# A change to a kernel

A Trainium2 kernel in Tile. Each change is traced through the code before it is run; then its result is given, and at the end why.

## The inputs

From the reference program:

~~~python
D_MODEL = 1024
BATCH = 1
SEQ = 512
DEPTH = 1
D_MIX = D_MODEL
CONV_CH = D_MIX // 2
CONV_WIDTH = 31
FOX_HEADS = 8
FOX_HEAD_DIM = 64
FOX_WIDTH = FOX_HEADS * FOX_HEAD_DIM
Q_BLOCK = 128
N_MEM = 256
MEM_HEADS = 4
MEM_HEAD_DIM = 128
MEM_INNER = MEM_HEADS * MEM_HEAD_DIM
D_FF = 4 * D_MODEL
EPS = 1e-6
NEG_INF = -1e30
IN_COLS = 2 * CONV_CH + 3 * FOX_WIDTH + FOX_HEADS
DEPTH_2 = 2
N_MIXERS = 2
N_MLA_LAYERS = (DEPTH_2 + 1) // N_MIXERS
N_HYENA_LAYERS = DEPTH_2 // N_MIXERS
MLA_HEADS = 8
QK_NOPE_DIM = 128
QK_ROPE_DIM = 64
V_HEAD_DIM = 128
Q_LORA_RANK = 384
KV_LORA_RANK = 256
MLA_IN_DIM = Q_LORA_RANK + KV_LORA_RANK + QK_ROPE_DIM
ROPE_THETA = 10000.0
HYENA_ORDER = 2
HYENA_EMB_DIM = 33
HYENA_FILTER_WIDTH = 64
HYENA_FAST_DECAY = 0.3
HYENA_SLOW_DECAY = 1.5
HYENA_TARGET = 1e-2
SHORT_CONV_WIDTH = 3
D_FF_2 = 2816
FFN_CONV_WIDTH = 3
NORM_EPS = 1e-5
RMS_EPS = 1e-6
DEEPNORM_ALPHA = (2.0 * DEPTH_2) ** 0.25
DEEPNORM_BETA = (8.0 * DEPTH_2) ** -0.25
def setup_inputs(seed=0):
    out = dict(first_inputs(seed))
    for name, value in second_inputs(seed + 1).items():
        if name != "x":
            out[name + "_2"] = value
    return out
def setup_inputs(seed=0):
    import zlib
    import numpy as np
    out = dict(_drawn_inputs(seed))
    spreads = {}
    factors = {'mla_g_q_2': 8.0,
     'mla_g_kv_2': 8.0,
     'hy_freq_2': 4.566,
     'hy_d_bias_2': 4.884,
     'ln1_b_2': 2.675}
    for name, (base, spread) in spreads.items():
        noise = np.random.default_rng([zlib.crc32(name.encode()), seed]).standard_normal(out[name].shape)
        drawn = base * np.exp(spread * noise) if base else spread * noise
        out[name] = __import__('jax').numpy.asarray(drawn.astype(out[name].dtype))
    for name, factor in factors.items():
        out[name] = (out[name] * factor).astype(out[name].dtype)
    return out
~~~

## The kernel

This version passes the check below. Parts that the changes do not touch are left out, as marked.

~~~python
import math
from contextlib import ExitStack
import numpy as np
import concourse.bass as bass
import concourse.tile as tile
from concourse import mybir
from concourse._compat import with_exitstack
import concourse._compat as _compat
def _warn_once_fixed(msg, *args, **kwargs):
    kwargs.pop("level", None)
    pass
_compat.warn_once_per_call_stack = _warn_once_fixed
# ... lines 13 to 19 left out
R32 = mybir.dt.float32r
I32 = mybir.dt.int32
AF = mybir.ActivationFunctionType
OP = mybir.AluOpType
AX = mybir.AxisListType
D = 1024
T = 512
NT = 4
# ... lines 28 to 30 left out
class Act:
    def __init__(self, quads=None, pairs=None):
        self.quads, self.pairs = quads, pairs
    def part(self, j, k, a, b):
        if self.pairs is not None:
            return self.pairs[k // 2][:, j, k % 2, a:b]
        return self.quads[j][k // 4][:, k % 4, a:b]
    def hi(self, k, a=0, b=T):
        return self.part(0, k, a, b)
    def lo(self, k, a=0, b=T):
        return self.part(1, k, a, b)
class Kernel:
    def __init__(self, ctx, tc, ins, out, stop=None):
# ... lines 44 to 53 stand in the diff
        ctx.enter_context(tc.manual_schedule())
        self.n = 0
        self.units, self.groups = [], []
        self.nu = self.nl = self.live = 0
# ... lines 58 to 64 stand in the diff
    def S(self, shape, dt=R32):
        return self.p_S.tile(list(shape), dt, name=self.nm("S"), tag="S")
    def T4(self, shape=(128, 1024), dt=F32):
        return self.p_T4.tile(list(shape), dt, name=self.nm("T4"), tag="T4")
    def T2(self, shape=(128, 512), dt=F32):
        return self.p_T2.tile(list(shape), dt, name=self.nm("T2"), tag="T2")
    def sm(self, shape=(128, 8), dt=F32):
        return self.p_sm.tile(list(shape), dt, name=self.nm("sm"), tag="sm")
    def ps(self, shape=(128, 512)):
        return self.p_ps.tile(list(shape), F32, name=self.nm("ps"), tag="ps")
    def one(self, shape, dt=F32):
        return self.p_one.tile(list(shape), dt, name=self.nm("one"))
    def dram(self, shape, dt=F32):
        return self.p_dr.tile(list(shape), dt, name=self.nm("dram"))
    def hi(self, out, in_, scale=1.0):
        self.nc.scalar.activation(out, in_, AF.Copy, scale=scale)
    def lo(self, out, in_, hi, eng=None):
        (eng or self.nc.vector).tensor_tensor(out, in_, hi.bitcast(F32), op=OP.subtract)
    def split(self, hi, lo, in_):
        self.hi(hi, in_)
        self.lo(lo, in_, hi)
    def group(self, loads, units):
        g = dict(loads=loads, n=len(units))
        for key, view in units:
            self.units.append((key, len(self.groups), view))
        self.groups.append(g)
# ... lines 91 to 95 left out
            st = self.p_st.tile([128, 2048], F32, name=self.nm("st"), tag="st")
# ... lines 97 to 106 left out
    def prep(self):
        key, gi, view = self.units[self.nu]
        self.load_ahead()
        src, shape = view(self.groups[gi]["st"])
# ... lines 111 to 121 left out
    def pump(self, n=1):
        for _ in range(n):
            if self.nu < len(self.units) and self.live < self.wmax:
                self.prep()
# ... lines 126 to 129 left out
    def done(self, *keys):
        for k in keys:
            del self.wt[k]
            self.live -= 1
    def fill(self, n=1):
        for _ in range(n):
            while self.fillers:
                try:
                    next(self.fillers[0])
                    break
                except StopIteration:
                    self.fillers.pop(0)
# ... lines 142 to 147 stand in the diff
            view = lambda u: lambda st: (st[:, :K * 256].rearrange("p (k c) -> p k c", k=K)[:, :, u * 128:(u + 1) * 128], (K, 128))
            self.group([(0, K * 256, (K, 256), src)], [((name, m + u), view(u)) for u in range(2)])
    def g_rows(self, name, w, k0, nk, c0=0, nc_=1024):
        per = 1024 // nc_
        wr = w.rearrange("(k p) c -> p k c", p=128)
        for k in range(k0, k0 + nk, 2 * per):
            src = wr[:, k:k + 2 * per, c0:c0 + nc_]
            view = lambda u: lambda st: (st[:, u * 1024:(u + 1) * 1024], (1024,))
            self.group([(0, 2048, (2 * per, nc_), src)], [((name, (k - k0) // per + u), view(u)) for u in range(2)])
    def mm3(self, ps, a, b, start, stop):
        mm = self.nc.tensor.matmul
        mm(ps, a[0], b[0], start=start, stop=False)
        mm(ps, a[0], b[1], start=False, stop=False)
        mm(ps, a[1], b[0], start=False, stop=stop)
# ... lines 162 to 164 left out
    def fm(self, keys, act, K=8, mid=None, split=False, n=T, w=None, base=0):
# ... lines 166 to 184 left out
    def transpose(self, out, in_):
        self.nc.tensor.transpose(out, in_, self.ident[:in_.shape[0], :in_.shape[0]])
# ... lines 187 to 200 left out
        return Act(quads=[[self.S([128, 4, T]) for _ in range(2)] for _ in range(2)])
    def to_act(self, act, t, src, n=T):
# ... lines 203 to 254 left out
        st = self.sm((128, 2, 6))
# ... lines 256 to 276 left out
    def columns(self, rows):
        n = sum(r.shape[0] for r in rows)
        t = self.T2((128, 128))
        i = 0
        for r in rows:
            self.nc.gpsimd.dma_start(t[i:i + r.shape[0], :], r)
            i += r.shape[0]
        ps = self.ps()
        self.transpose(ps[:, :n], t[:n, :])
        c = self.one([128, n])
        self.nc.vector.tensor_copy(c, ps[:, :n])
        return c
    def constants(self):
        nc, A = self.nc, self.A
# ... lines 291 to 308 left out
    def mixer(self):
        nc, A, v = self.nc, self.A, self.nc.vector
# ... lines 311 to 314 left out
        hs = []
        for t in range(NT):
            xt = self.T4()
            (nc.scalar if t % 2 else nc.sync).dma_start(xt, x[t * 128:(t + 1) * 128, :])
            r = self.rms([xt], D, self.eps6)
            v.scalar_tensor_tensor(xt, xt, r, gpre[:, 0, :], op0=OP.mult, op1=OP.mult)
            self.to_act(act, t, xt)
            if t >= 1:
                self.pump(1)
# ... lines 324 to 329 stand in the diff
            for j in range(30, -1, -1):
                w = cw[:, j * 4 + c:j * 4 + c + 1]
                s = 30 - j
                if s == 0:
                    v.tensor_scalar(acc[:, c, :], u[:, c, :], w, cv[:, c:c + 1], op0=OP.mult, op1=OP.add)
                else:
                    v.scalar_tensor_tensor(acc[:, c, s:], u[:, c, :T - s], w, acc[:, c, s:], op0=OP.mult, op1=OP.add)
                yield
# ... lines 338 to 370 left out
        for kk in range(8):
            self.mm3(pf[:8, :], (wfs[:, 0, kk * 8:kk * 8 + 8], wfs[:, 1, kk * 8:kk * 8 + 8]), (act.hi(kk), act.lo(kk)), kk == 0, kk == 7)
        vt = [self.S([128, NT, T]) for _ in range(2)]
        self.need(*[("wv", i) for i in range(4)])
        wv = lambda kk, j: tuple(self.wt["wv", kk // 2][:, i, (kk % 2) * 512:(kk % 2 + 1) * 512] for i in range(2))
        for t in range(NT):
            p, = self.tm(t, act, 8, wv, (512,))
            self.split(vt[0][:, t, :], vt[1][:, t, :], p)
            if t == 0:
                ck, sel, cq = self.forget(pf, bf)
# ... lines 381 to 389 stand in the diff
        f, e = self.T2(), self.T2()
        f, e = f[:8, :], e[:8, :]
        v.tensor_scalar(f, pf[:8, :], bf, None, op0=OP.add)
        nc.scalar.activation(e, f, AF.Abs)
        nc.scalar.activation(e, e, AF.Exp, scale=-1.0)
        nc.scalar.activation(e, e, AF.Ln, scale=1.0, bias=1.0)
        v.tensor_scalar(f, f, 0.0, None, op0=OP.min)
        v.tensor_tensor(f, f, e, op=OP.subtract)
        tri = self.T4((128, 896))
        nc.gpsimd.dma_start(tri, A["c_tri"])
        pt = self.ps()
# ... lines 401 to 409 left out
        pq = self.ps()
        for j in range(NT):
            self.transpose(pq[:, j * 8:(j + 1) * 8], cum[:, j * 128:(j + 1) * 128])
        cq = self.one([128, NT, 8])
# ... lines 414 to 417 left out
        for b in (0, 64):
            self.hi(ck[b:b + 8, :], cum)
            self.lo(ck[b + 32:b + 40, :], cum, ck[0:8, :])
        st = self.T4()
        nc.gpsimd.dma_start(st, A["c_sel"])
        self.hi(sel, st)
        mk = self.T2((128, 2, 128))
        nc.gpsimd.dma_start(mk, A["c_mask"])
# ... lines 426 to 432 stand in the diff
        if cq is None:
            v.tensor_scalar(s[:, 2:3], s[:, 0:1], -scale, None, op0=OP.mult)
        else:
            v.tensor_scalar(s[:, 1:2], s[:, 0:1], cq, -1.0, op0=OP.add, op1=OP.mult)
            v.tensor_tensor(s[:, 2:3], s[:, 1:2], cq, op=OP.add)
# ... lines 438 to 455 stand in the diff
                each(i)
    def fox(self, q, k, vt, ck, sel, cq, cat):
        nc, v = self.nc, self.nc.vector
        items = []
        for m in range(4):
            for qp in range(2):
                for s in range(2):
                    items += self.fox_head(m, s, qp, q, k, vt, ck, sel, cq, cat)
        def each(i):
# ... lines 465 to 471 stand in the diff
        rb = slice(64 * s, 64 * s + 40)
        box = {}
        nk = 2 * qp + 2
        def scores(i):
            def f():
                ps = self.ps()
                n = 128 * (i + 1)
                qa = [q[j][r, m, i * 128:(i + 1) * 128] for j in range(2)]
                ka = [k[j][r, m, :n] for j in range(2)]
# ... lines 481 to 487 stand in the diff
                if i % 2 == 0:
                    box["pt"] = self.S([128, 2, 4, 256])
                    nc.gpsimd.memset(box["pt"][:, :, nk - 1, :128].bitcast(F32), 0.0)
                pt = box["pt"]
                c = slice((i % 2) * 128, (i % 2 + 1) * 128)
                ps = self.ps((128, 4, 128))
                for j in range(i + 1):
                    self.transpose(ps[:, j, :], p[:, j * 128:(j + 1) * 128])
                self.split(pt[:, 0, :i + 1, c], pt[:, 1, :i + 1, c], ps[:, :i + 1, :])
            return f
        def value():
            pt = box["pt"]
# ... lines 500 to 503 left out
            hi, lo = [cat.quads[a][1][r, m, qp * 256:(qp + 1) * 256] for a in range(2)]
            self.split(hi, lo, ps[r, :256])
        return [(scores(2 * qp), trans(2 * qp), None), (scores(2 * qp + 1), trans(2 * qp + 1), value)]
    def conv_norm(self, acc, cv, cat):
# ... lines 508 to 520 left out
        nc.scalar.activation(rs, pv, AF.Sqrt, scale=1.0, bias=self.eps6)
        v.reciprocal(rs, rs)
        for c in range(4):
            v.tensor_tensor(acc[:, c, :], acc[:, c, :], rs, op=OP.mult)
            nc.scalar.activation(acc[:, c, :], acc[:, c, :], AF.Silu, scale=cv[:, 4 + c:5 + c], bias=cv[:, 8 + c:9 + c])
            hi, lo = cat.quads[0][0][:, c, :], cat.quads[1][0][:, c, :]
            v.tensor_copy(hi, acc[:, c, :])
            self.lo(lo, acc[:, c, :], hi)
    def memkv_weights(self):
# ... lines 530 to 536 stand in the diff
        for t in range(2):
# ... lines 538 to 549 stand in the diff
            ps = self.ps()
            for k in range(8):
                self.mm3(ps[:, :256], self.cols(("mk", h), k), (mt[0][:, k, :], mt[1][:, k, :]), k == 0, k == 7)
# ... lines 553 to 558 stand in the diff
        for t in range(2):
            ps = self.ps()
            for k in range(8):
                w = self.wt["mv", k // 2]
# ... lines 563 to 570 stand in the diff
        self.g_rows("mo", A["w_mo"], 0, 4)
    def mem(self, act, kT, vT, mid):
        nc, v = self.nc, self.nc.vector
        keys = [("mq", h) for h in range(4)]
        q = [self.S([128, 4, T]) for _ in range(2)]
        pq = self.fm(keys, act, split=True, mid=mid)
        self.done(*keys)
# ... lines 578 to 581 left out
        scale = 128.0 ** -0.5
        items = []
        def head(h):
            box = {}
            def scores(i):
                def f():
                    ps = self.ps()
                    qa = [q[a][:, h, i * 128:(i + 1) * 128] for a in range(2)]
                    self.mm3(ps[:, :256], qa, [kT[:, a, h, :] for a in range(2)], True, True)
                    return self.softmax(ps, 256, scale)
                return f
            def trans(i):
                def f(p):
                    if i == 0:
                        box["pt"] = self.S([128, 2, 2, T])
                    pt = box["pt"]
                    c = slice(i * 128, (i + 1) * 128)
                    ps = self.ps((128, 4, 128))
                    for j in range(2):
                        self.transpose(ps[:, j, :], p[:, j * 128:(j + 1) * 128])
                    self.split(pt[:, 0, :, c], pt[:, 1, :, c], ps[:, :2, :])
                return f
            def value():
                pt = box["pt"]
                ps = self.ps()
                for j in range(2):
                    self.mm3(ps, [vT[:, a, j, h * 128:(h + 1) * 128] for a in range(2)], [pt[:, a, j, :] for a in range(2)], j == 0, j == 1)
                self.split(att.quads[0][0][:, h, :], att.quads[1][0][:, h, :], ps)
# ... lines 610 to 673 stand in the diff
                for j in range(2):
                    d = y[t // 2][:, t % 2, j * 512:(j + 1) * 512]
                    if s == 0:
                        nc.scalar.copy(d, out[j])
# ... lines 678 to 687 stand in the diff
        return self.tail(gemm, lambda t, ps: chain(t, ps, y[t // 2][:, t % 2, :]), act2)
    def ffn_weights(self, l):
        A = self.A
        wu, wd = A["ffn_w_up_2"][l], A["ffn_w_down_2"][l]
        F = 2816
        wr = wu.rearrange("(k p) c -> p k c", p=128)
        self.fsteps = [2, 4, 4, 4, 4, 4]
        def ups(k0, n):
# ... lines 696 to 699 left out
        def dn(k0, n):
            for j in range(k0, k0 + n, 2):
                self.g_rows(f"fd{l}", wd, j, 2)
                self.rekey(2, j)
        k0 = [sum(self.fsteps[:i]) for i in range(len(self.fsteps) + 1)]
        ups(0, self.fsteps[0])
        for s, n in enumerate(self.fsteps):
            if s + 1 < len(self.fsteps):
                ups(k0[s + 1], self.fsteps[s + 1])
            dn(k0[s], n)
    def conv3(self, out, ps, w):
        v = self.nc.vector
        self.nc.scalar.activation(out, ps, AF.Copy, scale=w[1])
        v.scalar_tensor_tensor(out[:, 1:], ps[:, :T - 1], w[0], out[:, 1:], op0=OP.mult, op1=OP.add)
# ... lines 714 to 721 stand in the diff
        hid = {}
        def evac(j, pa, pg):
            a, g = self.T2(), self.T2()
            self.conv3(g, pg, [cw[i][:, 22 + j:23 + j] for i in range(3)])
            nc.scalar.activation(g, g, AF.Silu)
            self.conv3(a, pa, [cw[i][:, j:j + 1] for i in range(3)])
            v.tensor_tensor(a, a, g, op=OP.mult)
            h = hid[j // 2]
            self.split(h[:, 0, j % 2, :], h[:, 1, j % 2, :], a)
            self.pump(2)
            self.fill(1)
        def up(s):
            js = range(k0[s], k0[s + 1])
            for j in js[::2]:
                hid[j // 2] = self.S([128, 2, 2, T])
            for i in range(0, len(js), 2 if s == 0 else 1):
                part = js[i:i + 2] if s == 0 else js[i:i + 1]
# ... lines 739 to 744 stand in the diff
            out = [self.ps(), self.ps()]
            a, b = t * 128, (t + 1) * 128
            h = Act(pairs=hid)
            for k in range(k0[s], k0[s + 1]):
                for j in range(2):
                    self.mm3(out[j], (h.hi(k, a, b), h.lo(k, a, b)), self.row_unit(f"fd{l}")(k, j), k == k0[s], k == k0[s + 1] - 1)
            return out
        up(0)
        last = len(steps) - 1
        for s in range(len(steps)):
            if s < last:
                up(s + 1)
            keys = [(f"fd{l}", k) for k in range(k0[s], k0[s + 1])]
# ... lines 758 to 811 left out
        nc.scalar.activation(tmp, ang, AF.Sin, scale=0.5)
# ... lines 813 to 825 left out
    def mla_weights(self):
        A = self.A
        wr = A["mla_w_in_2"].rearrange("(k p) c -> p k c", p=128)
# ... lines 829 to 847 left out
    def mla(self, act, mid):
        nc, v, A = self.nc, self.nc.vector, self.A
# ... lines 850 to 853 left out
        keys = [("li", k) for k in range(8)]
        self.need(*keys)
        cq = [self.S([128, 4, T]) for _ in range(2)]
# ... lines 857 to 867 left out
        def trans(t, c):
            a, b = t * 128, (t + 1) * 128
            p1, p2 = self.ps((128, 4, 128)), self.ps((128, 4, 128))
# ... lines 871 to 936 left out
        self.wmax = 3
# ... lines 938 to 940 left out
        scale = 192.0 ** -0.5
        items = []
        def head(h):
            box = {}
# ... lines 945 to 947 left out
                def f():
                    if i == 1 and h == 3:
                        values(1)
                    if i == 2 and h < 7:
                        head_in(h + 1)
                    ps = self.ps()
                    o, a, b = qk[h], i * 128, (i + 1) * 128
                    self.mm3(ps, (o[:, 0, a:b], o[:, 1, a:b]), (o[:, 2, :], o[:, 3, :]), True, False)
                    self.mm3(ps, [qr[j][r, h // 2, a:b] for j in range(2)], [cq[j][r, 3, :] for j in range(2)], False, True)
                    return self.softmax(ps, T, scale)
                return f
            def trans_(i):
                def f(p):
                    if i % 2 == 0:
                        box[i // 2] = self.S([128, 2, 4, 256])
                    pt = box[i // 2]
                    c = slice((i % 2) * 128, (i % 2 + 1) * 128)
                    ps = self.ps((128, 4, 128))
                    for j in range(4):
                        self.transpose(ps[:, j, :], p[:, j * 128:(j + 1) * 128])
                    self.split(pt[:, 0, :, c], pt[:, 1, :, c], ps)
                return f
            def value(i):
                def f():
                    pt = box[i // 2]
                    if i == 1 and h % 2 == 0:
                        att[h // 2] = self.S([128, 2, 2, T])
                    if i == 1:
                        box["ps"] = self.ps()
                    ps = box["ps"]
                    c = slice((i // 2) * 256, (i // 2 + 1) * 256)
                    for j in range(4):
                        self.mm3(ps[:, c], [vals[g][a][:, j, hh * 128:(hh + 1) * 128] for a in range(2)], (pt[:, 0, j, :], pt[:, 1, j, :]), j == 0, j == 3)
                    if i == 3:
                        self.split(att[h // 2][:, 0, h % 2, :], att[h // 2][:, 1, h % 2, :], ps)
                return f
# ... lines 984 to 990 stand in the diff
        for j in range(2):
            st = self.T4((128, 4, 256))
            self.nc.gpsimd.dma_start(st, self.A[name][:, j])
            self.split(out[0][:, j], out[1][:, j], st)
        return out
    def filters(self):
        nc, v, A = self.nc, self.nc.vector, self.A
# ... lines 998 to 1005 left out
        F = self.dft("c_fwd")
        yield
        h = z[:33, :]
        for j in range(3):
            ps = self.ps()
            nc.tensor.matmul(ps[:64, :], ws[:h.shape[0], j, :], h, start=True, stop=True)
            x, tmp = self.T2()[:64, :], self.T2()[:64, :]
            v.tensor_scalar(x, ps[:64, :], c64[:, 1 + j:2 + j], c64[:, 0:1], op0=OP.add, op1=OP.mult)
# ... lines 1014 to 1016 left out
            yield
        hs = self.S([64, 2, T])
# ... lines 1019 to 1025 stand in the diff
            nc.gpsimd.dma_start(dc, dec[:, :, cs])
# ... lines 1027 to 1073 stand in the diff
        F, I = self.dft("c_fwd"), self.dft("c_inv_dft")
        cw = self.hcw
        V, G1, G2, Z3 = {}, {}, {}, {}
# ... lines 1077 to 1121 stand in the diff
            for n, (a, b, op) in enumerate(((0, 0, OP.subtract), (0, 1, OP.add))):
                v.tensor_tensor(t1, pair(u, 0), pair(kk, b), op=OP.mult)
                v.tensor_tensor(t2, pair(u, 1), pair(kk, 1 - b), op=OP.mult)
                v.tensor_tensor(t1, t1, t2, op=op)
                v.tensor_tensor(t2[:, 0, :], t1[:, 0, :], t1[:, 1, :], op=OP.add)
                v.tensor_tensor(t2[:, 1, :], t1[:, 0, :], t1[:, 1, :], op=OP.subtract)
                self.split(pq[0][:, 2 * n:2 * n + 2, :], pq[1][:, 2 * n:2 * n + 2, :], t2)
            return pq
        def inverse1(c, pq):
# ... lines 1131 to 1145 left out
        def inverse2(c, pq):
            Z3[c] = self.S([128, 2, 2, T])
            for i in range(2):
                ps = self.ps((128, 2, 256))
                for r in range(2):
                    n = 0
                    for a in range(2):
                        for m in range(2):
                            cc = slice(m * 256 + i * 128, m * 256 + (i + 1) * 128)
                            self.mm3(ps[:, r, :], [pq[b][:, 2 * a + r, cc] for b in range(2)], [I[b][:, a, 2 * m + r, :] for b in range(2)], n == 0, n == 3)
                            n += 1
# ... lines 1157 to 1174 stand in the diff
        self.constants()
        self.mixer_weights()
        self.memkv_weights()
        self.g_rows("wo", A["w_out"], 0, 8)
        self.mem_weights()
        self.mlp_weights()
        self.mla_weights()
        self.ffn_weights(0)
# ... lines 1183 to 1189 stand in the diff
                self.need(*keys)
                out = self.tm(t, act, K, self.row_unit(name))
                if t == NT - 1:
                    self.done(*keys)
                return out
            return gemm
# ... lines 1196 to 1202 stand in the diff
        mid = self.tail(tm8("wo", cat), lambda t, ps: self.rms_tail(t, ps, None, A["x"], xd[0], g[:, 0, :], g[:, 1, :]), act)
# ... lines 1204 to 1211 stand in the diff
        mid = self.tail(tm8("mo", att, 4), lambda t, ps: self.rms_tail(t, ps, None, xd[0], xd[1], g[:, 0, :], g[:, 1, :]), act)
        if stop("mem"):
# ... lines 1214 to 1220 stand in the diff
        self.wmax = 8
        att = self.mla(act2, mid)
        self.wmax = 10
        g = self.rows(A["ln1_g_2"][0], A["ln1_b_2"][0])
        act = self.new_act()
# ... lines 1226 to 1238 stand in the diff
        g = self.rows(A["ln1_g_2"][1], A["ln1_b_2"][1])
        act = self.new_act()
# ... lines 1241 to 1247 stand in the diff
        mid()
        for t in range(NT):
            y = self.load_x(x, t)
# ... lines 1251 to 1254 left out
def constants():
# ... lines 1256 to 1286 left out
    kk = np.stack([128 * m + s for m in range(2)])
# ... lines 1288 to 1324 left out
~~~

## The check

Each version is built for the chip and then run in the instruction-level simulator with its race detector on. The run must end, and the outputs must be finite and agree with the reference within bounds. A version can fail by a data race, a semaphore race, a deadlock, NaN or inf, wrong values, a read of memory that it has not written, or a refusal by the build. The simulator fills memory that was never written with NaN and refuses most reads of bytes that still belong to an earlier tile. Tile gives a tile its slot at its first write; tiles of one tag take their slots in the order in which the code first writes them, while other ready work may be reordered; a deadlock over slots is found when the kernel is built.

## Change 1, to the kernel above

~~~diff
--- before.py
+++ after.py
@@ -44,10 +44,10 @@
         self.tc, self.nc, self.A, self.out, self.stop = tc, tc.nc, ins, out, stop
         pool = lambda name, bufs, **kw: ctx.enter_context(tc.tile_pool(name=name, bufs=bufs, **kw))
         self.p_one = pool("one", 1)
-        self.p_S = pool("slots", 20)
+        self.p_S = pool("slots", 19)
         self.p_st = pool("stage", 2)
         self.p_T4 = pool("t4", 4)
-        self.p_T2 = pool("t2", 4)
+        self.p_T2 = pool("t2", 8)
         self.p_sm = pool("small", 24)
         self.p_ps = pool("psum", 8, space=bass.MemoryType.PSUM)
         self.p_dr = pool("scratch", 1, space=bass.MemoryType.DRAM)
@@ -58,7 +58,7 @@
         self.wmax = 4
         self.wt = {}
         self.lo_eng = [self.nc.vector]
-        self.fillers = []
+        self.fillers, self.back = [], []
     def nm(self, s):
         self.n += 1
         return f"{s}_{self.n}"
@@ -142,6 +142,17 @@
     def drain_fillers(self):
         while self.fillers:
             self.fill()
+    def bg(self, n=1):
+        for _ in range(n):
+            while self.back:
+                try:
+                    next(self.back[0])
+                    break
+                except StopIteration:
+                    self.back.pop(0)
+    def drain_bg(self):
+        while self.back:
+            self.bg()
     def g_cols(self, name, w, m0, nm, K=8):
         for m in range(0, nm, 2):
             src = w.rearrange("(k p) c -> p k c", p=128)[:, :, (m0 + m) * 128:(m0 + m + 2) * 128]
@@ -324,6 +335,11 @@
         r128 = lambda a: a.rearrange("(r c) -> r c", c=128)
         cw = self.columns([A["conv_w"].rearrange("j (m c) -> (j m) c", c=128)])
         cv = self.columns([r128(A[n]) for n in ("conv_b", "conv_ln_g", "conv_ln_b")])
+        self.hcw = self.columns([A["hy_w_short_2"].rearrange("j (m c) -> (j m) c", c=128)])
+        self.fcw = {}
+        for l in range(2):
+            cr = A["ffn_w_conv_2"][l].rearrange("j (m c) -> (j m) c", c=128)
+            self.fcw[l] = [self.columns([cr[j * 44:(j + 1) * 44]]) for j in range(3)]
         u = self.S([128, 4, T], F32)
         acc = self.S([128, 4, T], F32)
         def conv(c):
@@ -381,9 +397,13 @@
             self.fill(4)
         self.done(*[("wv", i) for i in range(4)])
         cat = self.new_act()
+        self.memory = []
+        self.back.append(self.memkv(self.memory))
         self.fox(q, k, vt, ck, sel, cq, cat)
         self.drain_fillers()
+        self.bg(3)
         self.conv_norm(acc, cv, cat)
+        self.drain_bg()
         return cat
     def forget(self, pf, bf):
         nc, A, v = self.nc, self.A, self.nc.vector
@@ -426,7 +446,7 @@
         self.maskr = cs[:, 3, :256].rearrange("p (a b) -> p a b", a=2)
         self.hi(self.maskr, mk)
         return ck, sel, cq
-    def softmax(self, ps, n, scale, cq=None):
+    def softmax(self, ps, n, scale, cq=None, act=False):
         nc, v = self.nc, self.nc.vector
         s = self.sm()
         v.tensor_reduce(s[:, 0:1], ps[:, :n], axis=AX.X, op=OP.max)
@@ -438,18 +458,21 @@
         p = self.T2()
         nc.scalar.activation(p[:, :n], ps[:, :n], AF.Exp, scale=scale, bias=s[:, 2:3], accum_out=s[:, 3:4])
         v.reciprocal(s[:, 4:5], s[:, 3:4])
-        v.tensor_scalar(p[:, :n], p[:, :n], s[:, 4:5], None, op0=OP.mult)
+        if act:
+            nc.scalar.activation(p[:, :n], p[:, :n], AF.Copy, scale=s[:, 4:5])
+        else:
+            v.tensor_scalar(p[:, :n], p[:, :n], s[:, 4:5], None, op0=OP.mult)
         return p
-    def attend(self, items, lag=2, each=None):
+    def attend(self, items, lag=3, vlag=2, each=None):
         n = len(items)
         st = {}
-        for i in range(n + lag + 1):
+        for i in range(n + lag + vlag):
             if i < n:
                 st[i] = items[i][0]()
             j = i - lag
             if 0 <= j < n:
                 items[j][1](st.pop(j))
-            j = i - lag - 1
+            j = i - lag - vlag
             if 0 <= j < n and items[j][2]:
                 items[j][2]()
             if each:
@@ -465,7 +488,7 @@
             self.fill(3)
             if i % 6 == 0:
                 self.pump(1)
-        self.attend(items, 2, each)
+        self.attend(items, 3, 2, each)
     def fox_head(self, m, s, qp, q, k, vt, ck, sel, cq, cat):
         nc, v = self.nc, self.nc.vector
         h, r = 2 * m + s, slice(64 * s, 64 * s + 64)
@@ -481,7 +504,7 @@
                 self.mm3(ps[:, :n], qa, ka, True, False)
                 nc.tensor.matmul(ps[:, n - 128:n], self.maskr[:, 0, :], self.maskr[:, 1, :], start=False, stop=False)
                 nc.tensor.matmul(ps[:, :n], sel[rb, h * 128:(h + 1) * 128], ck[rb, :n], start=False, stop=True)
-                return self.softmax(ps, n, 1.0, cq[:, i, h:h + 1])
+                return self.softmax(ps, n, 1.0, cq[:, i, h:h + 1], True)
             return f
         def trans(i):
             def f(p):
@@ -530,7 +553,7 @@
         A = self.A
         self.g_cols("mk", A["w_mk"], 0, 4)
         self.g_rows("mv", A["w_mv"], 0, 8, 0, 512)
-    def memkv(self):
+    def memkv(self, box):
         nc, A, v = self.nc, self.A, self.nc.vector
         g = self.rows(A["norm_memkv"])
         mt = [self.S([128, 8, 256]) for _ in range(2)]
@@ -538,12 +561,14 @@
             x = self.load_x(A["mem"], t)
             r = self.rms([x], D, self.eps6)
             v.scalar_tensor_tensor(x, x, r, g[:, 0, :], op0=OP.mult, op1=OP.mult)
+            yield
             for q in range(2):
                 ps = self.ps((128, 4, 128))
                 for j in range(4):
                     self.transpose(ps[:, j, :], x[:, (4 * q + j) * 128:(4 * q + j + 1) * 128])
                 c = slice(t * 128, (t + 1) * 128)
                 self.split(mt[0][:, 4 * q:4 * q + 4, c], mt[1][:, 4 * q:4 * q + 4, c], ps)
+                yield
         kT = self.S([128, 2, 4, 256])
         for h in range(4):
             self.need(("mk", h))
@@ -553,6 +578,7 @@
             self.done(("mk", h))
             self.split(kT[:, 0, h, :], kT[:, 1, h, :], ps[:, :256])
             self.pump(1)
+            yield
         vT = self.S([128, 2, 2, 512])
         keys = [("mv", i) for i in range(4)]
         self.need(*keys)
@@ -563,8 +589,9 @@
                 a = [mt[i][:, k, t * 128:(t + 1) * 128] for i in range(2)]
                 self.mm3(ps, a, [w[:, i, (k % 2) * 512:(k % 2 + 1) * 512] for i in range(2)], k == 0, k == 7)
             self.split(vT[:, 0, t, :], vT[:, 1, t, :], ps)
+            yield
         self.done(*keys)
-        return kT, vT
+        box.extend((kT, vT))
     def mem_weights(self):
         A = self.A
         self.g_cols("mq", A["w_mq"], 0, 4)
@@ -610,64 +637,67 @@
             return [(scores(i), trans(i), value if i == 3 else None) for i in range(4)]
         for h in range(4):
             items += head(h)
-        self.attend(items, 3, lambda i: (self.fill(1), self.pump(1 if i % 4 == 0 else 0)))
+        self.attend(items, 3, 2, lambda i: (self.bg(1), self.pump(1 if i % 4 == 0 else 0)))
         return att
     def row_unit(self, name):
         return lambda k, j: tuple(self.wt[name, k][:, i, j * 512:(j + 1) * 512] for i in range(2))
     def mlp_weights(self):
         A = self.A
-        ups = lambda s: [self.g_cols("up", A["w_up"], 4 * s + 2 * j, 2) or self.rekey(2, 4 * s + 2 * j) for j in range(2)]
-        dn = lambda s: [self.g_rows("dn", A["w_down"], 4 * s + 2 * j, 2) or self.rekey(2, 4 * s + 2 * j) for j in range(2)]
+        self.msteps = [4] + [2] * 12 + [4]
+        k0 = [sum(self.msteps[:i]) for i in range(len(self.msteps) + 1)]
+        def group(f, name, w, s):
+            for j in range(k0[s], k0[s + 1], 2):
+                f(name, w, j, 2)
+                self.rekey(2, j)
+        ups = lambda s: group(self.g_cols, "up", A["w_up"], s)
         ups(0)
-        for s in range(8):
-            if s < 7:
+        for s in range(len(self.msteps)):
+            if s + 1 < len(self.msteps):
                 ups(s + 1)
-            dn(s)
+            group(self.g_rows, "dn", A["w_down"], s)
     def rekey(self, n, add):
         self.units[-n:] = [((k[0], k[1] + add), g, w) for k, g, w in self.units[-n:]]
     def mlp(self, act, mid, chain, act2):
         nc, v = self.nc, self.nc.vector
         y = [self.S([128, 2, D], F32) for _ in range(2)]
         hid = {}
+        steps = self.msteps
+        k0 = [sum(steps[:i]) for i in range(len(steps) + 1)]
+        last = len(steps) - 1
+        def evac(m, ps):
+            h = hid[m // 2]
+            r = self.T2()
+            nc.scalar.activation(r, ps, AF.Relu)
+            v.tensor_tensor(r, r, r, op=OP.mult)
+            self.split(h[:, 0, m % 2, :], h[:, 1, m % 2, :], r)
         def up(s):
-            for j in range(2):
-                hid[2 * s + j] = self.S([128, 2, 2, T])
-            def evac(m, ps):
-                h = hid[m // 2]
-                r = self.T2()
-                nc.scalar.activation(r, ps, AF.Relu)
-                v.tensor_tensor(r, r, r, op=OP.mult)
-                self.split(h[:, 0, m % 2, :], h[:, 1, m % 2, :], r)
-                self.pump(1)
-                self.fill(1)
-            ms = range(4 * s, 4 * s + 4)
-            if s == 0:
-                keys = [("up", m) for m in ms]
-                ps = self.fm(keys, act, split=True, mid=mid)
+            ms = range(k0[s], k0[s + 1])
+            for j in ms[::2]:
+                hid[j // 2] = self.S([128, 2, 2, T])
+            n = len(ms) if s == 0 else 1
+            for i in range(0, len(ms), n):
+                keys = [("up", m) for m in ms[i:i + n]]
+                ps = self.fm(keys, act, split=s == 0, mid=mid)
                 self.done(*keys)
-                for m, p in zip(ms, ps):
+                self.pump(n)
+                for m, p in zip(ms[i:i + n], ps):
                     evac(m, p)
-            else:
-                for m in ms:
-                    p, = self.fm([("up", m)], act)
-                    self.done(("up", m))
-                    evac(m, p)
+                self.bg(1)
         def down(s, t):
-            h = Act(pairs={i: hid[i] for i in (2 * s, 2 * s + 1)})
+            h = Act(pairs=hid)
             out = [self.ps(), self.ps()]
-            for kk in range(4):
-                k = 4 * s + kk
+            a, b = t * 128, (t + 1) * 128
+            for k in range(k0[s], k0[s + 1]):
                 for j in range(2):
-                    a, b = t * 128, (t + 1) * 128
-                    self.mm3(out[j], (h.hi(k, a, b), h.lo(k, a, b)), self.row_unit("dn")(k, j), kk == 0, kk == 3)
+                    self.mm3(out[j], (h.hi(k, a, b), h.lo(k, a, b)), self.row_unit("dn")(k, j), k == k0[s], k == k0[s + 1] - 1)
             return out
         up(0)
-        for s in range(8):
-            if s < 7:
+        for s in range(last + 1):
+            if s < last:
                 up(s + 1)
-            keys = [("dn", 4 * s + i) for i in range(4)]
+            keys = [("dn", k) for k in range(k0[s], k0[s + 1])]
             self.need(*keys)
-            if s == 7:
+            if s == last:
                 break
             for t in range(NT):
                 out = down(s, t)
@@ -678,10 +708,11 @@
                     else:
                         v.tensor_tensor(d, out[j], d, op=OP.add)
                 self.pump(1)
-                self.fill(1)
+                self.bg(1)
             self.done(*keys)
+        self.drain_bg()
         def gemm(t):
-            out = down(7, t)
+            out = down(last, t)
             if t == NT - 1:
                 self.done(*keys)
             return out
@@ -714,8 +745,7 @@
         v.scalar_tensor_tensor(out[:, :T - 1], ps[:, 1:], w[2], out[:, :T - 1], op0=OP.mult, op1=OP.add)
     def ffn(self, l, act, mid, xsrc, chain, act2):
         nc, v, A = self.nc, self.nc.vector, self.A
-        cr = A["ffn_w_conv_2"][l].rearrange("j (m c) -> (j m) c", c=128)
-        cw = [self.columns([cr[j * 44:(j + 1) * 44]]) for j in range(3)] if l not in self.fcw else self.fcw[l]
+        cw = self.fcw[l]
         y = [self.S([128, 2, D], F32) for _ in range(2)]
         steps = self.fsteps
         k0 = [sum(steps[:i]) for i in range(len(steps) + 1)]
@@ -739,6 +769,7 @@
                 keys = [(f"fu{l}", u * 22 + j) for j in part for u in (1, 0)]
                 ps = self.fm(keys, act, split=s == 0, mid=mid)
                 self.done(*keys)
+                self.pump(2)
                 for n, j in enumerate(part):
                     evac(j, ps[2 * n + 1], ps[2 * n])
         def down(s, t):
@@ -984,7 +1015,7 @@
             return [(scores(i), trans_(i), value(i) if i % 2 else None) for i in range(4)]
         for h in range(8):
             items += head(h)
-        self.attend(items, 2, lambda i: (self.fill(1), self.pump(1)))
+        self.attend(items, 3, 2, lambda i: self.pump(1))
         return Act(pairs=att)
     def dft(self, name):
         out = [self.S([128, 2, 4, 256]) for _ in range(2)]
@@ -1019,7 +1050,6 @@
         self.split(hs[:, 0, :], hs[:, 1, :], h)
         fo = A["hy_fw_out_2"].rearrange("k (o d c) -> k o d c", o=2, d=2)
         dec = A["c_decay"]
-        self.kd = [self.dram([4, 128, 2048]) for _ in range(2)]
         for c in range(4):
             cs = slice(c * 256, (c + 1) * 256)
             dc = self.T4((128, 4, 256))
@@ -1027,47 +1057,47 @@
             for o in range(2):
                 wr = self.T2((64, 2, 256))
                 nc.gpsimd.dma_start(wr, fo[:, o, :, cs])
-                sd = self.T2((64, 2, 256))
-                v.tensor_tensor(sd[:, 0, :], wr[:, 0, :], wr[:, 1, :], op=OP.add)
-                v.tensor_tensor(sd[:, 1, :], wr[:, 0, :], wr[:, 1, :], op=OP.subtract)
-                w = self.S([64, 2, 2, 256])
-                self.split(w[:, 0], w[:, 1], sd)
                 db = self.T2((1, 256))
                 nc.gpsimd.dma_start(db, A["hy_d_bias_2"][o:o + 1, cs])
                 yield
-                SD = [self.S([128, 4, 2, 256]) for _ in range(2)]
-                for t in range(4):
-                    ps = self.ps((128, 2, 256))
-                    self.mm3(ps, [hs[:, i, t * 128:(t + 1) * 128] for i in range(2)], [w[:, i] for i in range(2)], True, True)
-                    s = self.T2((128, 2, 256))
-                    v.tensor_tensor(s, ps, dc[:, t, None, :].to_broadcast([128, 2, 256]), op=OP.mult)
-                    if t == 0:
-                        v.tensor_tensor(s[0:1, 0, :], s[0:1, 0, :], db, op=OP.add)
-                    self.split(SD[0][:, t], SD[1][:, t], s)
+                for a in range(2):
+                    sd = self.T2((64, 256))
+                    v.tensor_tensor(sd, wr[:, 0, :], wr[:, 1, :], op=OP.subtract if a else OP.add)
+                    w = self.T2((64, 2, 256), R32)
+                    self.split(w[:, 0], w[:, 1], sd)
+                    SD = self.S([128, 2, 4, 256])
                     yield
-                kk = self.S([128, 4, 2, 256], F32)
-                self.forward(F, lambda t, a: [SD[i][:, t, a, :] for i in range(2)], kk)
-                nc.gpsimd.dma_start(self.kd[o][c].rearrange("p (a b c) -> p a b c", a=4, b=2), kk)
-                yield
-    def forward(self, F, src, out):
+                    for t in range(0, 4, 2):
+                        ps = self.ps((128, 2, 256))
+                        for i in range(2):
+                            self.mm3(ps[:, i, :], [hs[:, j, (t + i) * 128:(t + i + 1) * 128] for j in range(2)], [w[:, j] for j in range(2)], True, True)
+                        s = self.T2((128, 2, 256))
+                        v.tensor_tensor(s, ps, dc[:, t:t + 2, :], op=OP.mult)
+                        if t == 0 and a == 0:
+                            v.tensor_tensor(s[0:1, 0, :], s[0:1, 0, :], db, op=OP.add)
+                        self.split(SD[:, 0, t:t + 2], SD[:, 1, t:t + 2], s)
+                        yield
+                    kk = self.T4((128, 2, 2, 256))
+                    for m in range(2):
+                        self.forward(F, lambda t, a: [SD[:, i, t, :] for i in range(2)], kk, m, a, 0)
+                        yield
+                    nc.gpsimd.dma_start(self.kd[o][c][:, a * 1024:(a + 1) * 1024].rearrange("p (a b c) -> p a b c", a=2, b=2), kk)
+    def forward(self, F, src, out, m, a, base):
         nc, v = self.nc, self.nc.vector
-        for m in range(2):
-            for a in range(2):
-                ps = self.ps((128, 2, 256))
-                for r in range(2):
-                    for j in range(2):
-                        t = 2 * r + j
-                        self.mm3(ps[:, r, :], [F[i][:, a, t, m * 128:(m + 1) * 128] for i in range(2)], src(t, a), j == 0, j == 1)
-                odd = self.T2((128, 256))
-                nc.scalar.copy(odd, ps[:, 1, :])
-                v.tensor_tensor(out[:, 2 * a, m, :], ps[:, 0, :], odd, op=OP.add)
-                v.tensor_tensor(out[:, 2 * a + 1, m, :], ps[:, 0, :], odd, op=OP.subtract)
+        ps = self.ps((128, 2, 256))
+        for r in range(2):
+            for j in range(2):
+                t = 2 * r + j
+                self.mm3(ps[:, r, :], [F[i][:, a, t, m * 128:(m + 1) * 128] for i in range(2)], src(t, a), j == 0, j == 1)
+        odd = self.T2((128, 256))
+        nc.scalar.copy(odd, ps[:, 1, :])
+        v.tensor_tensor(out[:, base, m, :], ps[:, 0, :], odd, op=OP.add)
+        v.tensor_tensor(out[:, base + 1, m, :], ps[:, 0, :], odd, op=OP.subtract)
     def hyena_weights(self):
         w = self.A["hy_w_in_2"]
-        for c in range(4):
-            for part in range(3):
-                self.g_cols(f"h{part}", w, part * 8 + 2 * c, 2)
-                self.rekey(2, 2 * c)
+        for part, c in ((0, 0), (1, 0), (2, 0), (0, 1), (1, 1), (2, 1), (0, 2), (1, 2), (2, 2), (0, 3), (1, 3), (2, 3)):
+            self.g_cols(f"h{part}", w, part * 8 + 2 * c, 2)
+            self.rekey(2, 2 * c)
         self.g_rows("ho", self.A["hy_w_o_2"], 0, 8)
     def hyena(self, act, mid):
         nc, v, A = self.nc, self.nc.vector, self.A
@@ -1077,45 +1107,49 @@
         def par(x, t):
             r, j = divmod(t, 2)
             return x[:, r + 256 * j:r + 256 * j + 255:2]
-        def win(part, c, split=False):
-            keys = [(f"h{part}", 2 * c + i) for i in range(2)]
-            if split:
-                ps = self.fm(keys, act, split=True, mid=mid)
-                self.done(*keys)
-            for i in range(2):
-                if split:
-                    p = ps[i]
+        late = []
+        def flush():
+            while late:
+                late.pop(0)()
+        def post(part, c, i, p):
+            m = part * 8 + 2 * c + i
+            w3 = [cw[:, j * 24 + m:j * 24 + m + 1] for j in range(3)]
+            if part == 2:
+                if i == 0:
+                    G2[c] = self.T4((128, 2, T))
+                self.conv3(G2[c][:, i, :], p, w3)
+                return
+            x = self.T2()
+            self.conv3(x, p, w3)
+            def turn():
+                if i == 0:
+                    if part == 0:
+                        V[c] = self.S([128, 2, 4, 256])
+                    else:
+                        G1[c] = self.T4((128, 4, 256))
+                pt = self.ps((128, 4, 128))
+                for t in range(4):
+                    self.transpose(pt[:, t, :], par(x, t))
+                cc = slice(i * 128, (i + 1) * 128)
+                if part == 0:
+                    self.split(V[c][:, 0, :, cc], V[c][:, 1, :, cc], pt)
                 else:
-                    p, = self.fm([keys[i]], act)
-                    self.done(keys[i])
-                m = part * 8 + 2 * c + i
-                w3 = [cw[:, j * 24 + m:j * 24 + m + 1] for j in range(3)]
-                if part == 2:
-                    if i == 0:
-                        G2[c] = self.T4((128, 2, T))
-                    self.conv3(G2[c][:, i, :], p, w3)
-                else:
-                    x = self.T2()
-                    self.conv3(x, p, w3)
-                    if i == 0:
-                        if part == 0:
-                            V[c] = self.S([128, 2, 4, 256])
-                        else:
-                            G1[c] = self.T4((128, 4, 256))
-                    pt = self.ps((128, 4, 128))
-                    for t in range(4):
-                        self.transpose(pt[:, t, :], par(x, t))
-                    cc = slice(i * 128, (i + 1) * 128)
-                    if part == 0:
-                        self.split(V[c][:, 0, :, cc], V[c][:, 1, :, cc], pt)
-                    else:
-                        nc.scalar.copy(G1[c][:, :, cc], pt)
-                self.pump(1)
+                    nc.scalar.copy(G1[c][:, :, cc], pt)
+            late.append(turn)
+        def win(part, c, i):
+            key = (f"h{part}", 2 * c + i)
+            p, = self.fm([key], act)
+            self.done(key)
+            self.pump(1)
+            flush()
+            post(part, c, i, p)
         def transform(o, c, z):
             kk = self.S([128, 4, 2, 256], F32)
             nc.gpsimd.dma_start(kk, self.kd[o][c].rearrange("p (a b c) -> p a b c", a=4, b=2))
             u = self.S([128, 4, 2, 256], F32)
-            self.forward(F, lambda t, a: [z[:, i, t, :] for i in range(2)], u)
+            for m in range(2):
+                for a in range(2):
+                    self.forward(F, lambda t, a: [z[:, i, t, :] for i in range(2)], u, m, a, 2 * a)
             t1, t2 = self.T4((128, 2, 512)), self.T4((128, 2, 512))
             pair = lambda x, a: x[:, 2 * a:2 * a + 2].rearrange("p a b c -> p a (b c)")
             pq = [self.S([128, 4, 512]) for _ in range(2)]
@@ -1157,18 +1191,31 @@
                 x = self.T2()
                 v.tensor_tensor(x.rearrange("p (t r) -> p r t", r=2), ps, G2[c][:, i, :].rearrange("p (t r) -> p r t", r=2), op=OP.mult)
                 self.split(Z3[c][:, 0, i, :], Z3[c][:, 1, i, :], x)
-        win(0, 0, True)
-        win(1, 0)
+        keys = [("h0", i) for i in range(2)] + [("h1", i) for i in range(2)]
+        ps = self.fm(keys, act, split=True, mid=mid)
+        self.done(*keys)
+        self.pump(2)
+        for n, p in enumerate(ps):
+            post(n // 2, 0, n % 2, p)
+        win(2, 0, 0)
+        win(2, 0, 1)
         for c in range(4):
-            p1 = transform(0, c, V.pop(c))
-            win(2, c)
-            z = inverse1(c, p1)
-            if c < 3:
-                win(0, c + 1)
-            p2 = transform(1, c, z)
-            if c < 3:
-                win(1, c + 1)
-            inverse2(c, p2)
+            more = c < 3
+            flush()
+            pq = transform(0, c, V.pop(c))
+            if more:
+                win(0, c + 1, 0)
+                win(0, c + 1, 1)
+            z = inverse1(c, pq)
+            if more:
+                win(1, c + 1, 0)
+            pq = transform(1, c, z)
+            if more:
+                win(1, c + 1, 1)
+            if c:
+                win(2, c, 0)
+                win(2, c, 1)
+            inverse2(c, pq)
         return Act(pairs=Z3)
     def run(self):
         A = self.A
@@ -1183,7 +1230,6 @@
         self.hyena_weights()
         self.ffn_weights(1)
         xd = [self.dram([T, D]) for _ in range(7)]
-        self.fcw = {}
         def tm8(name, act, K=8):
             keys = [(name, k) for k in range(K)]
             def gemm(t):
@@ -1196,7 +1242,7 @@
         def stop(name):
             return self.stop == name
         cat = self.mixer()
-        kT, vT = self.memkv()
+        kT, vT = self.memory
         g = self.rows(A["norm_mix_post"], A["norm_mem_pre"])
         act = self.new_act()
         self.wmax = 10
@@ -1204,8 +1250,7 @@
         if stop("mix"):
             return self.finish(mid, xd[0])
         self.wmax = 5
-        for _ in self.filters():
-            pass
+        self.kd = [self.dram([4, 128, 2048]) for _ in range(2)]
         att = self.mem(act, kT, vT, mid)
         g = self.rows(A["norm_mem_post"], A["norm_mlp_pre"])
         act = self.new_act()
@@ -1214,7 +1259,8 @@
             return self.finish(mid, xd[1])
         g = self.rows(A["norm_mlp_post"])
         act2 = self.new_act()
-        self.wmax = 6
+        self.wmax = 5
+        self.back.append(self.filters())
         mid = self.mlp(act, mid, lambda t, ps, y: self.rms_tail(t, ps, y, xd[1], xd[2], g[:, 0, :], None), act2)
         if stop("mlp"):
             return self.finish(mid, xd[2])
@@ -1226,13 +1272,12 @@
         mid = self.tail(tm8("lo", att), lambda t, ps: self.ln_tail(t, ps, None, xd[2], xd[3], g[:, 0, :], g[:, 1, :]), act)
         if stop("mla"):
             return self.finish(mid, xd[3])
-        self.wmax = 6
+        self.wmax = 8
         g = self.rows(A["ln2_g_2"][0], A["ln2_b_2"][0])
         act2 = self.new_act()
         mid = self.ffn(0, act, mid, xd[3], lambda t, ps, y: self.ln_tail(t, ps, y, None, xd[4], g[:, 0, :], g[:, 1, :]), act2)
         if stop("ffn1"):
             return self.finish(mid, xd[4])
-        self.hcw = self.columns([A["hy_w_short_2"].rearrange("j (m c) -> (j m) c", c=128)])
         self.wmax = 3
         z = self.hyena(act2, mid)
         self.wmax = 10
@@ -1241,7 +1286,7 @@
         mid = self.tail(tm8("ho", z), lambda t, ps: self.ln_tail(t, ps, None, xd[4], xd[5], g[:, 0, :], g[:, 1, :]), act)
         if stop("hy"):
             return self.finish(mid, xd[5])
-        self.wmax = 6
+        self.wmax = 8
         g = self.rows(A["ln2_g_2"][1], A["ln2_b_2"][1])
         self.ffn(1, act, mid, xd[5], lambda t, ps, y: self.ln_tail(t, ps, y, None, self.out, g[:, 0, :], g[:, 1, :]), None)
     def finish(self, mid, x):
~~~

### Trace

1. Hunks in order.
 - Pools: tag S 20→19 slots, T2 4→8. A `back` list, `bg` and `drain_bg` are added.
 - Mixer: `hcw` and `fcw` columns move here. `memkv` becomes a generator run around `conv_norm`.
 - `softmax` gains an ACT normalise. `attend` gains `vlag`, and all callers use lags 3 and 2.
 - `mlp`: steps become 4, 2×12, 4.
 - `ffn`: reads `self.fcw[l]` and adds a pump.
 - `filters`: split by `a`, staged in T2/T4, run under `mlp`. `forward` does one (m, a) pair per call.
 - `hyena`: transposes deferred through `late`, new window order.
 - `run`: `kd` created earlier, `wmax` changes to 5, 8 and 8.

2. Space. An S tile `[128,4,512]` fp32 is 8192 B, and T2 is 2048 B. The change is −8192 + 4·2048 = 0. The column tiles have the same shapes, so the total does not grow.

3. Names. `self.fcw = {}` and its fill precede `ffn`, and the reset in `run` is removed. `hcw` is built in `mixer`, before `hyena`. `self.memory` is filled by `box.extend((kT, vT))`, and `self.drain_bg()` runs before `return cat`. `kd` is set before `self.back.append(self.filters())`. `msteps` comes from `mlp_weights`, called in `run` before use. All are written first.

4. ACT normalise: `activation(p, p, AF.Copy, scale=s[:, 4:5])`. Is a per-partition scale legal with Copy? `conv3` already uses `AF.Copy, scale=w[1]` with a column, and the Trainium skill on ScalarE describes scale as an immediate or a `[128,1]` pointer operand. The reciprocal on VectorE is ordered before it by Tile's tracking.

5. Fox slots at lag 3, vlag 2. Pair p allocates `pt` at iteration 2p+3, and its value runs at 2p+6. The next pair allocates at 2p+5, the one after at 2p+7, so two `pt` are live. The sum is q 2, k 2, vt 2, u, acc, the constant tile behind `maskr` (taken as S), cat 2 (only `quads[a][1]` is written in `fox`), pt 2 and weights 4 = 17. This fits. Four `p` tiles are live in T2's eight slots.

6. `memkv` starts only after `fox` has been emitted, as `each` calls no `bg`. Then cat 4, acc, a row tile, mt 2, kT, vT and weights 4 make 14. After `bg(3)` both q halves of t=0 are emitted, so its `x` does not span `conv_norm`. Keys mk then mv follow the loading order.

7. The `wo` tail: cat 4, act 4, kT and vT 2, wo 8, and `g`. At two rows `g` is 8 KiB, so it is likely an S tile, giving 19. Could pumping to `wmax = 10` ask for more? That would be 21, above even the old 20. Whether `tail` pumps before the last gemm is in lines left out, so this stays a risk and not a finding.

8. `mem`: `pt` allocates at 4h+3 and its value runs at 4h+8, while the next allocates at 4h+7. Two are live. q 2, att 2, kT/vT 2, pt 2 and weights 5 fit.

9. `mlp` keys: 4+24+4 = 32 blocks = 4096/128. Each `group` call makes two units named 0 and 1, rekeyed by j. The load order up0, up1, dn0, up2, dn1 matches consumption: `up(s + 1)` precedes `need` of dn s. `Act(pairs=hid)` indexes `k // 2`, filled by `hid[j // 2]` for even j.

10. `mlp` slots: y 2, act 4, hid 3 at the ends (2+1), weights 5, g 1, filters hs 1, F 2, SD 1 = 19. A new SD waits only for matmuls emitted earlier. `drain_bg()` precedes the tail that first writes act2, and act is dead by then. No excess.

11. Filter values. `SD` is `[128,2,4,256]`. `s` is `[128,2,256]` over t and t+1, multiplied by `dc[:, t:t+2, :]`. The bias goes to t=0, a=0, row 0, as before. `w` is T2 in R32, 64 partitions, matching `hs`. `kk` covers 2·2·256 = 1024 columns, stored at `a*1024`, so old index 2a and 2a+1 land where `transform` reads them. Both `a` halves are written. Two groups share one bank, but group 0 has ended before group 1's start clears the bits, and the PSUM page says data stays.

12. Filter temporaries: wr, db and w persist, while sd, s, odd and the relu `r` are short, so T2's eight hold. T4 holds `dc` and `kk`, with two more free.

13. `ffn`: y 2, act 4, hid 4, weights 8, g 1 = 19. In its tail hid 2, act2 4, y 2, g 1 and weights 8 make 17.

14. `hyena` first `fm` takes four keys with `wmax = 3`. Would `need` stall? The four wv keys at `wmax` 4 do not settle it. `prep` as printed has no bound, and the `wmax` test stands in `pump`. The body of `need` is left out. The eight li keys likewise do not exceed 8.

15. `hyena` slots: F 2, I 2, act 4, weights 3 = 11. At c=2 in `transform(1)`: Z3 2, V next 1, z 1, kk, u, pq 2 = 8, total 19. At c=3 in `transform(0)`: Z3 3, V, kk, u, pq 2 = 8, total 19. `Z3[3]` comes after kk and u die. At entry up to eight weights may be live, but Z3 is then empty.

16. Deferred turns: V[c+1] half 0 is flushed by `win(0, c+1, 1)` and half 1 by `win(1, c+1, 0)`. G1 half 1 is flushed by the next win or by `flush()` at the loop top, before `inverse1`. T4 at c=0: G1, G2, t1, t2 = 4; afterwards at most 3. Weight order (0,c),(1,c),(2,c) equals the call order.

17. `mla`: values come two iterations later than before, at 4h+6 and 4h+8, still with two `pt` live. `vals` of group 0 ends at iteration 20, and `att[2]` is first written at 22. Some other tiles are in lines left out, and the visible sum is below 19.

18. Forecast: no ordering or value fault appears. Several phases meet 19 slots exactly, so a build-time slot deadlock is the main risk. The riskiest new access is the filter output, read as `kk` in `transform`; `self.drain_bg()` before the mlp tail closes it. A pass is expected.

Verdict before the run: it passes the check (chance of passing: 77 in 100).

### Result

The version passed the check.

## Why change 1 passed

A near version deadlocked:

~~~text
DeadlockException: Deadlock detected!
Tile S_1513_9927 (needed by I-9928, InstActivation from kernel.py::80) is waiting for a slot of tag 'S' of pool 'slots' (bufs=19); all of that tag's slots are held by S_1362_8658, S_1363_8659, S_1364_8660, S_1365_8661, S_1410_9009, S_1415_9016, S_1416_9017, S_1437_9279, S_1438_9280, S_1483_9648, S_1484_9649, S_1489_9705, S_1492_9720, S_1494_9726, S_1497_9779, S_1499_9785, S_1504_9850, S_1506_9856, S_1511_9921.
Tile st_1529_10109 (needed by I-10110, InstDMACopy from kernel.py::104) is waiting for a slot of tag 'st' of pool 'stage' (bufs=2); all of that tag's slots are held by st_1505_9853, st_1512_9924.
[cut]
~~~

From that version to this one:

~~~diff
--- before.py
+++ after.py
@@ -1273,5 +1273,5 @@
         if stop("mla"):
             return self.finish(mid, xd[3])
-        self.wmax = 9
+        self.wmax = 8
         g = self.rows(A["ln2_g_2"][0], A["ln2_b_2"][0])
         act2 = self.new_act()
@@ -1287,5 +1287,5 @@
         if stop("hy"):
             return self.finish(mid, xd[5])
-        self.wmax = 9
+        self.wmax = 8
         g = self.rows(A["ln2_g_2"][1], A["ln2_b_2"][1])
         self.ffn(1, act, mid, xd[5], lambda t, ps, y: self.ln_tail(t, ps, y, None, self.out, g[:, 0, :], g[:, 1, :]), None)
~~~

One place that needs all 19 S slots is `ffn`; the trace counts 19 in other phases too. In a middle step these are live: `act` 4, the `g` row tile 1, `y` 2, `hid` 4 (two tiles for step s and two for the next, since `up(s + 1)` runs before `down`) and weights up to `wmax`. With `self.wmax = 8` the sum is exactly 19, and `pump` preps a unit only while `self.live < self.wmax`.

The near version set 9, which asks for 20. Its message lists 19 holders, and by their numbering they likely match: S_1362 to S_1365 `act`, S_1410 `g`, S_1415 and S_1416 `y`, S_1437, S_1438, S_1483 and S_1484 `hid`, and eight weights from S_1489 to S_1511. The waiting S_1513 is then the ninth weight; its writer is an InstActivation, as `hi` in a split issues. That write likely stands ahead of the work that would free a slot. The message does not name the `ffn` call; the first is likely.

The rule comes from the message and the code: a tile whose tag's slots are all held waits, and nothing emitted earlier may free one here. Only the two `wmax` lines differ between the versions. The deadlock arose in the build, so it gave no program for a chip.

The trace in hindsight. Step 13 decided it: 2 + 4 + 4 + 8 + 1 = 19, which agrees with the 19 holders that the message lists, as grouped above by their numbering.

Step 16 is false in "Weight order (0,c),(1,c),(2,c) equals the call order": from c = 1 the calls are h0 and h1 of c+1, then h2 of c, so the two h2 units are loaded first and held. Two held plus one in use is 3, still `wmax`.

Step 17 is false in "`att[2]` is first written at 22": `tile()` is called at 22, but the split writes it at `i == 3`, iteration 24.

Steps 7 and 14 left doubts on unprinted `tail` and `need`; the pass settles that neither deadlocks this build.

To carry over. When a change trades pool slots against a prefetch limit such as `wmax`, add up the live tiles of that tag in a middle step of each phase, both generations of hidden tiles included, and compare the sum with `bufs`.
